# A change to a kernel

A Trainium2 kernel in raw Bass. Each change is traced through the code before it is run; then its result is given, and at the end why.

## The inputs

From the reference program:

~~~python
D_MODEL = 1024
BATCH = 1
SEQ = 512
DEPTH = 1
GRID_W = 64
CTX_LEN = 256
GLA_HEADS = 4
GLA_DK = 64
GLA_DV = 128
GLA_WIDTH = GLA_HEADS * GLA_DV
GATE_RANK = 16
GATE_NORMALIZER = 16.0
CHUNK = 64
POOL_WINDOWS = (2, 4, 8, 16)
POOL_GROUP = 128
POOL_WIDTH = POOL_GROUP * len(POOL_WINDOWS)
MIX_WIDTH = GLA_WIDTH + POOL_WIDTH
Q_COLS = GLA_HEADS * GLA_DK
K_COLS = GLA_HEADS * GLA_DK
V_COLS = GLA_WIDTH
G_COLS = GLA_WIDTH
A_COLS = 2 * GATE_RANK
P_COLS = POOL_WIDTH
OFF_K = Q_COLS
OFF_V = OFF_K + K_COLS
OFF_G = OFF_V + V_COLS
OFF_A = OFF_G + G_COLS
OFF_P = OFF_A + A_COLS
IN_COLS = OFF_P + P_COLS
N_GROUPS = 4
EXPERTS_PER_GROUP = 8
N_EXPERTS = N_GROUPS * EXPERTS_PER_GROUP
TOP_K_INNER = 2
D_EXPERT = 256
EPS = 1e-6
DEPTH_2 = 2
N_A_LAYERS = DEPTH_2 // 2
N_B_LAYERS = DEPTH_2 - N_A_LAYERS
GDN_HEADS = 8
GDN_DK = 128
GDN_DV = 128
GDN_KDIM = GDN_HEADS * GDN_DK
GDN_VDIM = GDN_HEADS * GDN_DV
QKV_DIM = 2 * GDN_KDIM + GDN_VDIM
CONV_WIDTH = 4
SB_HEADS = 8
def setup_inputs(seed=0):
    out = dict(first_inputs(seed))
    for name, value in second_inputs(seed + 1).items():
        if name != "x":
            out[name + "_2"] = value
    return out
def setup_inputs(seed=0):
    import zlib
    import numpy as np
    out = dict(_drawn_inputs(seed))
    spreads = {}
    factors = {'attn_norm_2': 5.377,
     'ffn_norm_2': 5.193,
     'gdn_o_gain_2': 8.0,
     'kv_norm_2': 23.134,
     'k_gain_2': 22.888,
     'sb_q_gain_2': 26.708}
    for name, (base, spread) in spreads.items():
        noise = np.random.default_rng([zlib.crc32(name.encode()), seed]).standard_normal(out[name].shape)
        drawn = base * np.exp(spread * noise) if base else spread * noise
        out[name] = __import__('jax').numpy.asarray(drawn.astype(out[name].dtype))
    for name, factor in factors.items():
        out[name] = (out[name] * factor).astype(out[name].dtype)
    return out
~~~

## The kernel

This version passes the check below. Parts that the changes do not touch are left out, as marked.

~~~python
from contextlib import ExitStack
import numpy as np
import concourse.bass as bass
from concourse import mybir
F32 = mybir.dt.float32
U8 = mybir.dt.uint8
F32R = mybir.dt.float32r
ALU = mybir.AluOpType
ACT = mybir.ActivationFunctionType
AX = mybir.AxisListType
P = 128
D = 1024
KT = D // P
T = 512
TT = T // P
CTX = 256
TA = T + CTX
EPS = 1e-6
SLOTS = 8
NEXP = 32
FF = 2816
FT = FF // P
HEADS = 8
GRID_W = 64
ROWS = T // GRID_W
WINDOWS = (2, 4, 8, 16)
LEVELS = 6
# ... lines 28 to 37 left out
        self.at, n = {}, 0
# ... lines 39 to 47 left out
TABLES = Cols([("ident", P), ("ones", P), ("fold", 2), ("hot", 15), ("incl", P), ("strict", P), ("after", P),
# ... lines 49 to 78 left out
        count = [np.clip(np.arange(n) + hi + 1, 0, n) - np.clip(np.arange(n) - lo, 0, n) for n in (ROWS, GRID_W)]
# ... lines 80 to 88 left out
    blocks, at = [], {}
# ... lines 90 to 101 left out
def flat(ap):
    return ap.rearrange("p a n -> p (a n)")
def program(nc, xT, ctxT, stream, experts, small, params, heads8, wdec, table, windows, outT):
    with ExitStack() as ctx:
        home = {}
# ... lines 107 to 110 left out
        def over(name, shape, dt, below, skip=0):
            return nc.alloc_sbuf_tensor_at(name, shape, dt, offset=home[below] + skip)
        live = []
        def sem(name):
            live.append(nc.alloc_semaphore(name))
            return live[-1]
# ... lines 117 to 122 left out
        ring = sb("ring", [P, SLOTS, 1024])
        ring_lo = over("ring_lo", [P, SLOTS, 1024], F32R, "ring")
        res = sb("res", [P, KT, T])
        hn = sb("hn", [P, KT, T])
        par = sb("par", [P, PARAMS.n])
        tab = sb("tab", [P, TABLES.n])
# ... lines 129 to 131 left out
        ps = ctx.enter_context(nc.psum_tensor("ps", [P, 8, 512], F32))
# ... lines 133 to 137 left out
        ones = tab[:, TABLES["ones"]]
        def col(name, i=0):
            a = PARAMS.at[name][0] + i
            return par[:, a:a + 1]
        block_in = [kept_sem(f"block_in{s}") for s in range(SLOTS)]
        blocks_done = kept_sem("blocks_done")
# ... lines 144 to 199 left out
        def norm(name, src, dst, gain, shift=None, n=T, also=None, loads=None):
# ... lines 201 to 237 left out
        def three(pe, out, w_hi, w_lo, a_hi, a_lo, start, stop):
            pe.matmul(out, w_hi, a_hi, start=start, stop=False)
            pe.matmul(out, w_lo, a_hi, start=False, stop=False)
            return pe.matmul(out, w_hi, a_lo, start=False, stop=stop)
# ... lines 242 to 249 left out
        mix = sb("mix", [P, KT, T], on=mixed)
# ... lines 251 to 258 left out
        SS = sb("SS", [P, 4, 12, P], on=gla)
# ... lines 260 to 266 left out
        h_hi, h_lo = over("h_hi", [P, KT, T], F32R, "SS"), over("h_lo", [P, KT, T], F32R, "hn")
# ... lines 268 to 270 left out
        w_hi, cum = over("in_whi", [P, 2, 1024], F32R, "kstT"), over("cum", [P, TA], F32, "kstT", 8192)
# ... lines 272 to 274 left out
        FIRST = TABLES["hot"].stop
# ... lines 276 to 281 left out
        cs_zero, cs_ready, squared, summed, root, row_kept, mod_turned, mod_ready, gready = (
            sem(n) for n in ("cs_zero", "cs_ready", "squared", "summed", "root", "row_kept", "mod_turned", "mod_ready",
                             "gready"))
        c_squared, c_summed, c_root = (sem(n) for n in ("c_squared", "c_summed", "c_root"))
        x2_in, folded = sem("x2_in"), sem("x_folded")
        h_scaled, h_rounded, h_split, c_scaled, c_rounded, c_split = (
            sem(n) for n in ("h_scaled", "h_rounded", "h_split", "c_scaled", "c_rounded", "c_split"))
        wd_zero, wd_in, wa_rounded, wa_split, w_rounded, w_split = (
            sem(n) for n in ("wd_zero", "wd_in", "wa_rounded", "wa_split", "in_w_rounded", "in_w_split"))
# ... lines 291 to 659 left out
        TILES, STEPS, AHEAD = (4, 5, 0, 3, 1, 2), 11, 3
# ... lines 661 to 664 left out
        sq = over("o_squares", [P, 4, T], F32, "kT")
# ... lines 666 to 675 left out
        OUT_BANK, WIN_BANK, MIX_BANK = (4, 4, 6, 6), (6, 6, 6, 4), (1, 4, 5, 1)
# ... lines 677 to 884 left out
                def gate(t):
                    ve.wait_ge(o_sq, t + 1)
                    ve.scalar_tensor_tensor(oT[:, :, tile_of(t)], oT[:, :, tile_of(t)], col("gla"), gs[:, :, tile_of(t)],
                                            ALU.mult, ALU.mult).then_inc(o_gated, 1)
# ... lines 889 to 923 left out
        def fast_project_out(name, act_in, first_block, gate, next_block, meanwhile=None, places=None):
# ... lines 925 to 931 left out
                    sem(f"{name}_{n}") for n in ("a_rounded", "a_split", "w_rounded", "used", "added"))
# ... lines 933 to 951 left out
                        def round_block(n):
                            b = first_block + n
                            act.wait_ge(block_in[b % SLOTS], 16 * (b // SLOTS + 1))
                            if n >= 2:
                                act.wait_ge(used, n - 1)
                            act.activation(w_hi[:, n % 2, :], ring[:, b % SLOTS, :], ACT.Copy).then_inc(w_rounded, 1)
# ... lines 958 to 964 left out
                        def rest_of_block(n):
                            ve.wait_ge(w_rounded, n + 1)
                            ve.tensor_tensor(w_lo[:, n % 2, :], ring[:, (first_block + n) % SLOTS, :],
                                             w_hi[:, n % 2, :].bitcast(F32), ALU.subtract).then_inc(blocks_done, 1)
# ... lines 969 to 1020 left out
        one = sb("one", [P, 8, TT, 1], on=moe)
# ... lines 1022 to 1048 left out
            sem(f"o_{n}") for n in ("a_rounded", "a_split", "w_rounded", "used", "added"))
# ... lines 1050 to 1064 left out
        sg = sb("sg", [P, 2, 256], on=moe)
# ... lines 1066 to 1315 left out
                def round_block(n):
                    b = BO + n
                    act.wait_ge(block_in[b % SLOTS], 16 * (b // SLOTS + 1))
                    if n >= 2:
                        act.wait_ge(o_used, n - 1)
                    act.activation(o_whi[:, n % 2, :], ring[:, b % SLOTS, :], ACT.Copy).then_inc(o_w_rounded, 1)
# ... lines 1322 to 1435 left out
                def rest_of_block(n):
                    ve.wait_ge(o_w_rounded, n + 1)
                    ve.tensor_tensor(o_wlo[:, n % 2, :], ring[:, (BO + n) % SLOTS, :],
                                     o_whi[:, n % 2, :].bitcast(F32), ALU.subtract).then_inc(blocks_done, 1)
# ... lines 1440 to 1626 left out
        Q = sb("Q", [P, HEADS, T], on=gdn)
        K = sb("K", [P, HEADS, T], on=gdn)
        Z = sb("Z", [P, HEADS, T], on=gdn)
# ... lines 1630 to 1639 left out
        sq = hctx[:, :, :].rearrange("p (u j b) t -> p u j (b t)", u=2, j=2)
        rs = sb("g_rs", [P, 2, 2, T], on=st)
# ... lines 1642 to 1644 left out
        relay, h_rounded, h_split, w_rounded, w_split = (
            sem(n) for n in ("g_relay", "g_h_rounded", "g_h_split", "g_w_rounded", "g_w_split"))
        merged, x_ready, squared_x, mean_sum, rooted_x, inverted_x, inv_out, fin_kept, scaled_x = (
            sem(f"j_{n}") for n in ("merged", "x_ready", "squared", "mean_sum", "rooted",
                                    "inverted", "inv_out", "fin_kept", "scaled"))
# ... lines 1650 to 1653 left out
        (gated_z, conv_step, conved, silued, squared, summed, mean_read, rooted, qk_step, qk_done) = (
            [sem(f"g_{n}{u}") for u in range(2)] for n in
            ("gated_z", "conv_step", "conved", "silued", "squared", "summed", "mean_read", "rooted",
             "qk_step", "qk_done"))
        with nc.Block() as block:
# ... lines 1659 to 1769 left out
                def rest_of_block(t, n):
                    pool.wait_ge(w_rounded, t * 8 + n + 1)
                    s = (BG + n) % SLOTS
                    pool.tensor_tensor(ring_lo[:, s, :], ring[:, s, :], g_w[:, n % 4, :].bitcast(F32), ALU.subtract
                                       ).then_inc(w_split, 1)
# ... lines 1775 to 1787 left out
            def _(act):
                def round_block(t, n):
                    s = (BG + n) % SLOTS
                    act.wait_ge(block_in[s], t * 16 + 16 * ((BG + n) // SLOTS + 1))
                    act.activation(g_w[:, n % 4, :], ring[:, s, :], ACT.Copy).then_inc(w_rounded, 1)
# ... lines 1793 to 1806 left out
                def round_x(t):
                    act.wait_ge(scaled_x, 8 * t + 8)
                    act.activation(inv_fin[:, t * P:(t + 1) * P], ps[:, 6 + t % 2, P:2 * P], ACT.Copy
                                   ).then_inc(fin_kept, 1)
                    for h in range(2):
                        act.activation(part(g_hi, t, h), part(hn, t, h), ACT.Copy).then_inc(h_rounded, 1)
# ... lines 1813 to 1973 left out
        KD = sb("KD", [P, HEADS, T], on=gdn)
# ... lines 1975 to 1985 left out
        S = {n: [sem(f"i_{n}{u}") for u in range(2)] for n in names}
# ... lines 1987 to 1996 left out
        with nc.Block() as block:
# ... lines 1998 to 2015 left out
            def _(pe):
# ... lines 2017 to 2054 left out
                def level(p, lv):
                    last = lv == LEVELS
# ... lines 2057 to 2187 left out
            def _(ve):
# ... lines 2189 to 2204 left out
                def read_products(p, u):
                    at = aT2[p % 2][:, u, :]
# ... lines 2207 to 2210 left out
                    ve.tensor_tensor(at, ps[:, 4 * u, :], at, ALU.mult).then_inc(S["dve"][u], 1)
# ... lines 2212 to 2247 left out
                for part in (difference, decays, read_products, first_level):
                    for u in range(2):
                        part(0, u)
# ... lines 2251 to 2278 left out
                            keep_kd(p + 1, 0)
                        if more and lv == 6:
                            keep_kd(p + 1, 1)
        st.close()
        retire()
        st = gdn.enter_context(ExitStack())
        St = sb("St", [P, HEADS, P], on=st)
        vn = sb("vn", [P, HEADS, P], on=st)
        nrm = sb("on_rows", [P, P], on=st)
        eps = sb("on_eps", [P, 1], on=st)
        sqb, tz = (hctx[:, :, :].rearrange("p a b -> p (a b)")[:, n * D:(n + 1) * D].rearrange("p (h t) -> p h t", t=P)
                   for n in range(2))
        w_hi, w_lo = over("t_whi", [P, 2, 1024], F32R, "KD"), over("t_wlo", [P, 2, 1024], F32R, "KD", 8192)
        a_hi, a_lo = over("gdnout_ahi", [P, KT, T], F32R, "K"), over("gdnout_alo", [P, KT, T], F32R, "Q")
        BGO = STREAM["gdnout"].start
        hot = TABLES["hot"].start + 7
        s_zero, ws_done, vn_done, so_done, sd_done, o_squared, o_kept2 = (
            [sem(f"{n}{g}") for g in range(2)]
            for n in ("s_zero", "ws_done", "vn_done", "so_done", "sd_done", "o_squared", "o_kept2"))
        s_next = [sem(f"s_next{g}") for g in range(2)]
        eps_set, n_sum, n_root, n_inv, a_done, w_rounded, used, added = (
            sem(f"on_{n}") for n in ("eps_set", "sum", "root", "inv", "a_done", "w_rounded", "used", "added"))
        n_back, z_scaled, x_ready, x_rounded, x_split = (
            [sem(f"on_{n}{g}") for g in range(2)] for n in ("back", "z_scaled", "x_ready", "x_rounded", "x_split"))
        def hs(g):
            return slice(4 * g, 4 * g + 4)
        def chunk(n):
            return slice(n * P, (n + 1) * P)
        def four_heads(x):
            return x.rearrange("p (h e) -> p h e", h=4)
        t_places = (over("t_hhi", [P, KT, T], F32R, "St"), over("t_hlo", [P, KT, T], F32R, "Z"),
                    over("t_act", [P, FT, T], F32, "mix"), over("t_sq", [P, KT, T], F32, "hn"),
                    over("t_rs", [P, T], F32, "St", 16384), over("t_ahi", [P, 2, T], F32R, "St", 18432),
                    over("t_alo", [P, 2, T], F32R, "St", 22528))
        PLACES = (4, 5, 6, 7, 0, 1, 2, 3)
        class Part:
            def __init__(self, **made):
                self.tensor, self.scalar, self.vector, self.gpsimd = (
# ... lines 2317 to 2497 stand in the diff
                                     ).then_inc(added, 1)
                    if beside is not None and n:
                        beside(ve, n - 1)
            return Part(tensor=tensor, scalar=scalar, vector=vector, gpsimd=gpsimd, scalar_beside=scalar_beside,
                        vector_beside=vector_beside, signals=(row_done, last_row, added))
        def last_heads(row_done, last_row, came):
            (copied, squared, summed, mean_read, rooted, inverted, normed, v_kept, h_rounded, h_split, w_rounded,
             used) = (sem(f"sb_{n}") for n in ("copied", "squared", "summed", "mean_read", "rooted", "inverted",
                                               "normed", "v_kept", "h_rounded", "h_split", "w_rounded", "used"))
            x_squared, x_added, x_summed, x_mean_read, x_eps_set, x_column, x_rooted = (
                sem(f"sb_x_{n}") for n in ("squared", "added", "summed", "mean_read", "eps_set", "column", "rooted"))
            h_hi, h_lo = t_places[0:2]
            kv_hi = over("t_kvhi", [P, KT, T], F32R, "mix")
            dead = home["tab"] + 4 * TABLES["level"].start
            kv_lo = over("t_kvlo", [P, KT, T], F32R, "tab", -(-(dead - 128) // 256) * 256 + 128 - home["tab"])
            sq_x = K
            x_mean = over("sb_mean", [P, T], F32, "St", 16384)
            x_eps = over("sb_eps", [P, 2, T], F32, "St", 18432)
            x_diag = over("sb_diag", [P, TT, P], F32, "St", 22528)
            x_inv = over("sb_inv", [P, TT, 1], F32, "St", 24576)
            sq = hctx[:, :, :].rearrange("p (j b) t -> p j (b t)", b=2)
            roots = [t_places[3][:, n, :] for n in range(8)]
            B2 = STREAM["sbq"].start
            TILES, BLOCKS = 2 * HEADS, 2 * HEADS + KT
            sums_after = {5: range(0, 4), 9: range(4, 8), 13: range(8, 12), 15: range(12, 16)}
            def bank(n):
                return ps[:, PLACES[n % 8], :]
            def tensor(pe):
                def sums(g):
                    for j in range(4):
                        pe.wait_ge(copied, 4 * g + j + 1)
                        pe.wait_ge(squared, 4 * g + j + 1)
                        pe.matmul(bank(4 * g + j), ones, sq[:, j, :], start=True, stop=True
                                  ).then_inc(summed, 1)
                for n in range(TILES):
                    g, j = n // 4, n % 4
                    if j == 2 and g:
# ... lines 2535 to 2540 left out
                    x_hi, x_lo = (h_hi, h_lo) if n < HEADS else (kv_hi, kv_lo)
                    for i, k in enumerate(PLACES if n == 0 else range(KT)):
                        c = slice(k * P, (k + 1) * P)
                        if n in (0, HEADS):
                            pe.wait_ge(h_split, n + i + 1)
                        m = three(pe, bank(n), w_hi[:, n % 2, c], w_lo[:, n % 2, c],
                                  x_hi[:, k, :], x_lo[:, k, :], i == 0, i == KT - 1)
                    m.then_inc(used, 1)
                    if n == 2:
                        pe.wait_ge(x_added, KT - 1)
                        pe.matmul(bank(7), ones, sq_x[:, 0, :], start=True, stop=True).then_inc(x_summed, 1)
                sums(TILES // 4 - 1)
                pe.wait_ge(mean_read, TILES)
                for k in range(KT):
                    pe.wait_ge(blocks_done, B2 + TILES + k + 1)
                    for n in range(8):
                        t, c = n // 2, slice((n % 2) * 512, (n % 2) * 512 + 512)
                        tokens = slice(t * P, (t + 1) * P)
                        m = three(pe, ps[:, n, :], kv_hi[:, k, tokens], kv_lo[:, k, tokens],
                                  w_hi[:, k % 2, c], w_lo[:, k % 2, c], k == 0, k == KT - 1)
                    m.then_inc(used, 1)
            def gpsimd(pool):
                pool.wait_ge(blocks_done, B2)
                for n in range(2):
                    pool.wait_ge(w_rounded, n + 1)
# ... lines 2566 to 2573 left out
            def round_block(act, n):
                s = (B2 + n) % SLOTS
                act.wait_ge(block_in[s], 16 * ((B2 + n) // SLOTS + 1))
                if n == 0:
                    act.wait_ge(row_done, FT - 1)
                if n == 1:
                    act.wait_ge(last_row, KT)
                act.activation(w_hi[:, n % 2, :], ring[:, s, :], ACT.Copy).then_inc(w_rounded, 1)
            def round_tile(act, n):
                k = PLACES[n]
                act.wait_ge(came, n + 1)
                act.activation(h_hi[:, k, :], res[:, k, :], ACT.Copy, scale=col("attn", KT + k)).then_inc(h_rounded, 1)
            def scalar(act):
                def round_kv(part):
                    for k in part:
                        act.activation(kv_hi[:, k, :], res[:, k, :], ACT.Copy, scale=col("kvn", k)
                                       ).then_inc(h_rounded, 1)
                def root(n):
# ... lines 2592 to 2597 left out
                for k in range(KT):
                    act.activation(sq_x[:, k, :], res[:, k, :], ACT.Square).then_inc(x_squared, 1)
                for n in range(BLOCKS):
                    act.wait_ge(used, n + 1)
                    g, j = n // 4, n % 4
                    if n < TILES:
                        dst = (Q if g < 2 else K)[:, n % HEADS, :]
                        act.activation(dst, bank(n), ACT.Copy).then_inc(copied, 1)
# ... lines 2606 to 2609 left out
                    if n < TILES:
                        if g:
                            act.wait_ge(summed, 4 * (g - 1) + j + 1)
                        act.activation(sq[:, j, :], bank(n), ACT.Square).then_inc(squared, 1)
# ... lines 2614 to 2621 left out
            def rest_of_tile(ve, n):
                k = PLACES[n]
                ve.wait_ge(h_rounded, n + 1)
                ve.scalar_tensor_tensor(h_lo[:, k, :], res[:, k, :], col("attn", KT + k), h_hi[:, k, :].bitcast(F32),
                                        ALU.mult, ALU.subtract).then_inc(h_split, 1)
            def vector(ve):
# ... lines 2628 to 2644 left out
                def rest_of_block(n):
                    ve.wait_ge(w_rounded, n + 1)
                    ve.tensor_tensor(w_lo[:, n % 2, :], ring[:, (B2 + n) % SLOTS, :], w_hi[:, n % 2, :].bitcast(F32),
                                     ALU.subtract).then_inc(blocks_done, 1)
                def normalise(n):
                    dst, gain = (Q, col("qgain")) if n < HEADS else (K, col("kgain"))
# ... lines 2651 to 2657 left out
                for n in range(BLOCKS):
# ... lines 2659 to 2668 left out
                    for m in sums_after.get(n, ()):
# ... lines 2670 to 2672 left out
                        which = 0 if m < HEADS else 1
# ... lines 2674 to 2685 left out
        with nc.Block() as block:
# ... lines 2687 to 2752 left out
            def _(ve):
# ... lines 2754 to 2778 left out
                def rest_of_block(n):
                    ve.wait_ge(w_rounded, n + 1)
                    ve.tensor_tensor(w_lo[:, n % 2, :], ring[:, (BGO + n) % SLOTS, :],
                                     w_hi[:, n % 2, :].bitcast(F32), ALU.subtract).then_inc(blocks_done, 1)
# ... lines 2783 to 2796 left out
                last = TT - 1
# ... lines 2798 to 2833 left out
            def _(act):
                def round_block(n):
                    b = BGO + n
                    act.wait_ge(block_in[b % SLOTS], 16 * (b // SLOTS + 1))
                    if n >= 2:
                        act.wait_ge(used, n - 1)
                    act.activation(w_hi[:, n % 2, :], ring[:, b % SLOTS, :], ACT.Copy).then_inc(w_rounded, 1)
                def round_x(n):
                    for g in range(2):
                        act.wait_ge(x_ready[g], n + 1)
                        act.activation(a_hi[:, hs(g), chunk(n)], Q[:, hs(g), chunk(n)], ACT.Copy
                                       ).then_inc(x_rounded[g], 1)
# ... lines 2846 to 2875 left out
        SIDE = ((512, 384), (1024, 256), (896, P))
# ... lines 2877 to 2888 left out
        with nc.Block() as block:
            @block.tensor
            def _(pe):
                def scores(h):
# ... lines 2893 to 2895 left out
                    for a in range(TT):
                        own = slice(a * P, (a + 1) * P)
                        pe.matmul(z[:, own], K[:, h, own], Q[:, h, own], start=a == 0, stop=False,
                                  skip_group_check=True)
                        if a < TT - 1:
                            at, wide = SIDE[a]
                            pe.matmul(z[:, at:at + wide], K[:, h, own], Q[:, h, T - wide:T], start=a < 2, stop=False,
                                      skip_group_check=True)
# ... lines 2904 to 2907 left out
                def rests(h):
                    z = packed_ps(h)
                    def take(x):
                        def one(out, w, at, wide):
# ... lines 2912 to 2925 left out
                def values(h):
# ... lines 2927 to 2930 left out
                    for a in range(TT):
                        own = slice(a * P, (a + 1) * P)
                        m = pe.matmul(out[:, own], V[:, a, h, :], att[:, h % 2, own], start=a == 0, stop=False,
                                      skip_group_check=True)
                        if a < TT - 1:
                            at, wide = SIDE[a]
# ... lines 2937 to 2948 left out
            def _(act):
# ... lines 2950 to 2960 left out
                def weights(h):
                    act.wait_ge(rest_done, h + 1)
                    if h >= 2:
                        act.wait_ge(o_done, h - 1)
                    act.activation(att[:, h % 2, :], packed_ps(h), ACT.Exp).then_inc(att_done, 1)
# ... lines 2966 to 2997 left out
        a_hi, a_lo = over("sbout_ahi", [P, KT, T], F32R, "mix"), over("sbout_alo", [P, KT, T], F32R, "K")
        BSO = STREAM["sbout"].start
        a_rounded, a_split, w_rounded, used, added, stored = (
            sem(f"sbout_{n}") for n in ("a_rounded", "a_split", "w_rounded", "used", "added", "stored"))
        ff1 = feed_forward(1, used, added)
        with nc.Block() as block:
# ... lines 3004 to 3027 left out
            def _(act):
                def round_block(n):
                    b = BSO + n
                    act.wait_ge(block_in[b % SLOTS], 16 * (b // SLOTS + 1))
                    if n >= 2:
                        act.wait_ge(used, n - 1)
                    act.activation(w_hi[:, n % 2, :], ring[:, b % SLOTS, :], ACT.Copy).then_inc(w_rounded, 1)
# ... lines 3035 to 3044 left out
                def rest_of_block(n):
                    ve.wait_ge(w_rounded, n + 1)
                    ve.tensor_tensor(w_lo[:, n % 2, :], ring[:, (BSO + n) % SLOTS, :], w_hi[:, n % 2, :].bitcast(F32),
                                     ALU.subtract).then_inc(blocks_done, 1)
# ... lines 3049 to 3114 left out
~~~

## The check

Each version is built for the chip and then run in the instruction-level simulator with its race detector on. The run must end, and the outputs must be finite and agree with the reference within bounds. A version can fail by a data race, a semaphore race, a deadlock, NaN or inf, wrong values, a read of memory that it has not written, or a refusal by the build. The simulator fills memory that was never written with NaN and refuses most reads of bytes that still belong to an earlier tile. The race detector takes semaphore waits and drains, with what follows from them, as order. Queue order serves between TensorE's matmuls and transposes, except in the row-tile case below; on another engine it does not order a compute instruction's write after an earlier compute instruction's read, whatever the distance. It also counts as data races, when nothing orders them, two engines on one PSUM bank and 32-partition quadrant, reads included; two matmuls from different row tiles of one tiling mode into one bank and quadrant; and two Pool instructions in which different Q7 cores both read or both write the same 16 partitions, the cores being counted from each operand's start partition. A wait on an engine's compute instruction covers its earlier compute instructions. Most reads of SBUF or PSUM bytes last written under another tensor's name are refused, padding included.

## Change 1, to the kernel above

~~~diff
--- before.py
+++ after.py
@@ -2317,181 +2317,370 @@
                     made[n] for n in ("tensor", "scalar", "vector", "gpsimd"))
                 self.scalar_beside, self.vector_beside = made.get("scalar_beside"), made.get("vector_beside")
                 self.signals = made["signals"]
+        HT = T // 2
+        x_first = (over("s_xhi", [P, 4, 4, HT], F32R, "St"), over("s_xlo", [P, 4, 4, HT], F32R, "Z"))
+        x_more = over("s_xmore", [P, 4, 4, HT], F32R, "tab",
+                      -(-(home["tab"] + 4 * TABLES["level"].start - 128) // 256) * 256 + 128 - home["tab"])
+        x_last = over("s_xlast", [P, 2, 4, HT], F32R, "St", 18432)
+        s_w = (over("s_wfirst", [P, 4, 2, 512], F32R, "hn"), over("s_wlast", [P, 3, 2, 512], F32R, "KD"))
+        x_raw = (over("s_xraw", [P, 4, 4, HT], F32, "Z"), over("s_xlraw", [P, 2, 4, HT], F32, "St", 18432),
+                 over("s_xmraw", [P, 4, 4, HT], F32, "tab",
+                      -(-(home["tab"] + 4 * TABLES["level"].start - 128) // 256) * 256 + 128 - home["tab"]))
+        s_raw = (over("s_wfraw", [P, 4, 2, 512], F32, "hn"), over("s_wlraw", [P, 3, 2, 512], F32, "KD"))
+        d_w = over("d_w", [P, 2, 2, 1024], F32R, "hn")
+        s_v = over("s_v", [P, 3, HT], F32, "mix", 4 * FT * T)
         def feed_forward(layer, came_used, came):
-            h_hi, h_lo, act_, sq, rs, a_hi, a_lo = t_places
+            act_, rs, a_hi, a_lo = (t_places[n] for n in (2, 4, 5, 6))
             sg = hctx[:, :, :].rearrange("p (a b) t -> p a (b t)", b=2)
             B0 = STREAM[f"gu{layer}"].start
             B1 = STREAM[f"down{layer}"].start
-            names = ("h_rounded", "h_split", "squared", "added_up", "summed", "root", "w_rounded", "tile_done",
+            names = ("x_ready", "x_formed", "x_rounded", "x_split", "squared", "added_up", "summed", "root",
+                     "formed", "w_rounded", "w_split", "product", "p_copied", "v_made", "u_made", "g_made",
                      "g_scaled", "silu", "u_scaled", "act_ready", "a_rounded", "a_split", "row_done", "last_row",
                      "added")
-            (h_rounded, h_split, squared, added_up, summed, root, w_rounded, tile_done, g_scaled, silu_done,
-             u_scaled, act_ready, a_rounded, a_split, row_done, last_row, added) = (
-                sem(f"ff_{n}{layer}") for n in names)
-            FIRST, TURN = 2, 4
-            turns = (FT - FIRST) // TURN
+            (x_ready, x_formed, x_rounded, x_split, squared, added_up, summed, root,
+             formed, w_rounded, w_split, product, p_copied, v_made, u_made, g_made,
+             g_scaled, silu_done, u_scaled, act_ready, a_rounded, a_split, row_done, last_row,
+             added) = (sem(f"ff_{n}{layer}") for n in names)
+            TURN = 4
+            turns = (FT - 2) // TURN
+            A11, A21S, S2, S3, A12, S4, A22 = range(7)
+            BANKS = (0, 1, 2, 3, 0, 1, 3)
+            X_SPLIT = (1, 4, 5, 6, 7, 8, 9)
+            p1, q_sum, w_sum = (s_v[:, n, :] for n in range(3))
+            def at(count, i, each):
+                return count if i is None else i * (TURN * each) + count
+            def w_of(o, rest):
+                return s_w[0][:, o, rest, :] if o < 4 else s_w[1][:, o - 4, rest, :]
+            def x_hi(o):
+                return x_first[0][:, o, :, :] if o < 4 else x_more[:, o - 4, :, :]
+            def x_lo(o):
+                return x_first[1][:, o, :, :] if o < 4 else x_last[:, o - 4, :, :] if o < 6 else x_more[:, 3, :, :]
+            def x_of(o):
+                return x_raw[0][:, o, :, :] if o < 4 else x_raw[1][:, o - 4, :, :] if o < 6 else x_raw[2][:, 3, :, :]
+            def raw_w(o):
+                return s_raw[0][:, o, 1, :] if o < 4 else s_raw[1][:, o - 4, 1, :]
+            def out_of(p, o):
+                return ps[:, 4 - 4 * (p % 2) + BANKS[o], 0:HT]
+            def block(n, which, i):
+                b = B0 + 2 * n + which
+                return b % SLOTS, at(16 * (b // SLOTS + 1), i, 4)
+            def weights(n, which, half):
+                return ring[:, (B0 + 2 * n + which) % SLOTS, half * 512:(half + 1) * 512]
             def tensor(pe):
-                def tile(j, bank, i=None):
-                    ahead = 0 if i is None else i * 2 * TURN
-                    pe.wait_ge(blocks_done, ahead + B0 + j + 1)
-                    for k in range(KT):
-                        if j == 0:
-                            pe.wait_ge(h_split, k + 1)
+                def times(p, o, i=None):
+                    if o == 0:
+                        pe.wait_ge(act_ready, at(p + 3, i, 1))
+                    if o in (0, 1):
+                        pe.wait_ge(w_split, at(6 * p + o + 1, i, 6))
+                    if o == 2:
+                        pe.wait_ge(w_split, at(6 * p + 5, i, 6))
+                    if o == 4:
+                        pe.wait_ge(p_copied, at(p + 1, i, 1))
+                    if o == 5:
+                        pe.wait_ge(w_split, at(6 * p + 6, i, 6))
+                        pe.wait_ge(v_made, at(2 * p + 2, i, 2))
+                    if o == 6:
+                        pe.wait_ge(blocks_done, at(B0 + 2 * p + 2, i, 2))
+                        pe.wait_ge(u_made, at(2 * p + 1, i, 2))
+                    for k in range(4):
                         c = slice(k * P, (k + 1) * P)
-                        m = three(pe, ps[:, bank, :], w_hi[:, j % 2, c], w_lo[:, j % 2, c],
-                                  h_hi[:, k, :], h_lo[:, k, :], k == 0, k == KT - 1)
-                    m.then_inc(tile_done, 1)
-                for j in range(3):
-                    tile(j, j)
-                pe.wait_ge(added_up, KT - 1)
-                pe.matmul(ps[:, 7, :], ones, sq[:, 0, :], start=True, stop=True).then_inc(summed, 1)
-                tile(3, 3)
+                        for last, w, x in ((0, 0, x_hi(o)), (0, 1, x_hi(o)), (1, 0, x_lo(o))):
+                            m = pe.matmul(out_of(p, o), w_of(o, w)[:, c], x[:, k, :], start=k == 0 and o < 4 and w < 1
+                                          and not last, stop=k == 3 and last == 1, skip_group_check=o >= 4)
+                    m.then_inc(product, 1)
+                for o in range(7):
+                    pe.wait_ge(x_split, X_SPLIT[o])
+                    times(0, o)
+                    if o == 1:
+                        pe.wait_ge(added_up, KT - 1)
+                        pe.matmul(ps[:, 3, :], ones, sg[:, 0, :], start=True, stop=True).then_inc(summed, 1)
                 with pe.Fori(0, turns) as i:
                     for q in range(TURN):
-                        p = FIRST + q
-                        pe.wait_ge(act_ready, i * TURN + p + 1)
-                        if q == 1:
+                        if q == 0:
                             pe.wait_ge(root, 1)
-                        for half in range(2):
-                            tile(2 * p + half, 2 * (p % 4) + half, i)
+                        for o in range(7):
+                            times(1 + q, o, i)
+                for o in range(7):
+                    times(FT - 1, o)
                 for f in range(FT):
                     pe.wait_ge(blocks_done, B1 + f + 1)
                     pe.wait_ge(a_split, f + 1)
                     for n in PLACES:
                         if f == 0:
-                            pe.wait_ge(act_ready, 4 + (FT - 2 if n >= 4 else FT - 1 if n < 2 else FT))
+                            pe.wait_ge(act_ready, 4 + (FT - 1 if n >= 4 else FT))
                         c = slice(n * P, (n + 1) * P)
-                        m = three(pe, ps[:, n, :], w_hi[:, f % 2, c], w_lo[:, f % 2, c],
+                        m = three(pe, ps[:, n, :], d_w[:, f % 2, 0, c], d_w[:, f % 2, 1, c],
                                   a_hi[:, f % 2, :], a_lo[:, f % 2, :], f == 0, f == FT - 1)
                         if f == FT - 1:
                             m.then_inc(last_row, 1)
                     if f < FT - 1:
                         m.then_inc(row_done, 1)
-            def round_block(act, j, i=None):
-                b = B0 + j
-                s, v = b % SLOTS, 16 * (b // SLOTS + 1)
-                act.wait_ge(block_in[s], v if i is None else i * 16 + v)
-                if j < 2:
-                    act.wait_ge(came_used, KT - 1 + j)
-                elif j >= 2 * FT + 2:
-                    act.wait_ge(row_done, j - 2 * FT - 1)
+            def round_down(act, f):
+                b = B1 + f
+                act.wait_ge(block_in[b % SLOTS], 16 * (b // SLOTS + 1))
+                if f < 2:
+                    act.wait_ge(product, 7 * (FT - 1) + 2 * f + 2)
                 else:
-                    act.wait_ge(tile_done, (0 if i is None else i * 2 * TURN) + j - 1)
-                act.activation(w_hi[:, j % 2, :], ring[:, s, :], ACT.Copy).then_inc(w_rounded, 1)
-            def rest_of_block(ve, j, i=None):
-                ve.wait_ge(w_rounded, (0 if i is None else i * 2 * TURN) + j + 1)
-                ve.tensor_tensor(w_lo[:, j % 2, :], ring[:, (B0 + j) % SLOTS, :], w_hi[:, j % 2, :].bitcast(F32),
+                    act.wait_ge(row_done, f - 1)
+                act.activation(d_w[:, f % 2, 0, :], ring[:, b % SLOTS, :], ACT.Copy).then_inc(w_rounded, 1)
+            def rest_of_down(ve, f):
+                ve.wait_ge(w_rounded, 7 * FT + f + 1)
+                ve.tensor_tensor(d_w[:, f % 2, 1, :], ring[:, (B1 + f) % SLOTS, :], d_w[:, f % 2, 0, :].bitcast(F32),
                                  ALU.subtract).then_inc(blocks_done, 1)
             def round_row(act, f):
                 if f >= 2:
                     act.wait_ge(row_done, f - 1)
+                else:
+                    act.wait_ge(product, 7 * (FT - 1) + S4 + 1)
                 act.wait_ge(act_ready, 4 + f + 1)
                 act.activation(a_hi[:, f % 2, :], act_[:, f, :], ACT.Copy).then_inc(a_rounded, 1)
             def rest_of_row(ve, f):
                 ve.wait_ge(a_rounded, f + 1)
                 ve.tensor_tensor(a_lo[:, f % 2, :], act_[:, f, :], a_hi[:, f % 2, :].bitcast(F32),
                                  ALU.subtract).then_inc(a_split, 1)
-            def round_tile(act, k):
+            def raw_of(k):
+                return x_raw[0][:, 0:4:3, k, :] if k < 4 else x_raw[1][:, 0:2, k - 4, :]
+            def scale_tile(act, k):
                 act.wait_ge(came, k + 1)
-                act.activation(h_hi[:, k, :], res[:, k, :], ACT.Copy, scale=col("ffn", 8 * layer + k)
-                               ).then_inc(h_rounded, 1)
+                gain = col("ffn", 8 * layer + k)
+                act.activation(raw_of(k), res[:, k, :].rearrange("p (h t) -> p h t", h=2), ACT.Copy, scale=gain
+                               ).then_inc(x_ready, 1)
+                if k < 4:
+                    act.activation(x_hi(0)[:, k, :], res[:, k, 0:HT], ACT.Copy, scale=gain).then_inc(x_rounded, 1)
             def square_tile(act, k):
-                act.activation(sq[:, k, :], res[:, k, :], ACT.Square).then_inc(squared, 1)
+                if k >= 4:
+                    act.wait_ge(added_up, k - 3)
+                act.activation(sg[:, k and 1 + (k - 1) % 3, :], res[:, k, :], ACT.Square).then_inc(squared, 1)
             def scalar_beside(act, n):
-                round_tile(act, n)
+                scale_tile(act, n)
                 square_tile(act, n)
+            def round_w(act, n, o, i=None):
+                if o == A11:
+                    act.wait_ge(block_in[block(n, 0, i)[0]], block(n, 0, i)[1])
+                if o in (A21S, S2, S3, S4):
+                    act.wait_ge(formed, at(4 * n + (A21S, S2, S3, S4).index(o) + 1, i, 4))
+                if o in (A11, A12, A22) and n:
+                    act.wait_ge(product, at(7 * (n - 1) + o + 1, i, 7))
+                src = {A11: weights(n, 0, 0), A12: weights(n, 0, 1), A22: weights(n, 1, 1)}.get(o)
+                act.activation(w_of(o, 0), raw_w(o) if src is None else src, ACT.Copy
+                               ).then_inc(w_rounded, 1)
+            def copy_first(act, p, i=None):
+                act.wait_ge(product, at(7 * p + 1, i, 7))
+                act.activation(p1, out_of(p, 0), ACT.Copy).then_inc(p_copied, 1)
+            def gate(act, p, i=None):
+                act.wait_ge(g_scaled, at(2 * p + 2, i, 2))
+                act.activation(sg[:, p % 4, :], sg[:, p % 4, :], ACT.Silu).then_inc(silu_done, 1)
             def scalar(act):
-                def gate(p, i=None):
-                    act.wait_ge(g_scaled, (0 if i is None else i * TURN) + p + 1)
-                    act.activation(sg[:, p % 4, :], sg[:, p % 4, :], ACT.Silu).then_inc(silu_done, 1)
-                round_block(act, 0)
+                def round_x(o, formed_, part=slice(0, 4)):
+                    act.wait_ge(x_formed, formed_)
+                    act.activation(x_hi(o)[:, part, :], x_of(o)[:, part, :], ACT.Copy
+                                   ).then_inc(x_rounded, 1)
+                def one_pair(p, i=None):
+                    copy_first(act, p, i)
+                    for o in range(5):
+                        round_w(act, p + 1, o, i)
+                    gate(act, p, i)
+                    for o in range(5, 7):
+                        round_w(act, p + 1, o, i)
+                for o in range(4):
+                    round_w(act, 0, o)
+                round_x(1, 1)
                 scalar_beside(act, KT - 2)
-                round_block(act, 1)
-                scalar_beside(act, KT - 1)
-                for j in range(2, 5):
-                    round_block(act, j)
+                round_x(2, 2, slice(0, 3))
+                scale_tile(act, KT - 1)
+                round_x(2, 5, slice(3, 4))
+                act.wait_ge(came_used, KT)
+                round_w(act, 0, 4)
+                square_tile(act, KT - 1)
+                round_x(3, 7)
+                copy_first(act, 0)
+                round_w(act, 0, 5)
+                round_x(4, 7)
+                round_w(act, 0, 6)
+                round_x(5, 7)
                 act.wait_ge(root, 1)
                 act.activation(rs[:, :], rs[:, :], ACT.Sqrt).then_inc(root, 1)
-                round_block(act, 5)
-                for p in range(FIRST):
-                    gate(p)
-                for f in range(FIRST):
-                    round_row(act, f)
+                round_x(6, 7)
+                for o in range(5):
+                    round_w(act, 1, o)
+                gate(act, 0)
+                for o in range(5, 7):
+                    round_w(act, 1, o)
                 with act.Fori(0, turns) as i:
                     for q in range(TURN):
-                        p = FIRST + q
-                        gate(p, i)
-                        round_block(act, 2 * p + 2, i)
-                        round_block(act, 2 * p + 3, i)
+                        one_pair(1 + q, i)
+                copy_first(act, FT - 1)
+                for f in range(2):
+                    round_down(act, f)
+                for f in range(2):
+                    round_row(act, f)
+                gate(act, FT - 1)
                 for f in range(1, FT):
-                    if f >= FIRST:
+                    if f >= 2:
                         round_row(act, f)
-                    if f + 1 < FT:
-                        round_block(act, 2 * FT + f + 1)
+                    if f + 1 < FT and f + 1 >= 2:
+                        round_down(act, f + 1)
             def gpsimd(pool):
                 pool.wait_ge(squared, 1)
                 for k in range(1, KT):
                     pool.wait_ge(squared, k + 1)
                     if k > 1:
                         pool.wait_ge(added_up, k - 1)
-                    pool.tensor_tensor(sq[:, 0, :], sq[:, 0, :], sq[:, k, :], ALU.add).then_inc(added_up, 1)
-            def rest_of_tile(ve, k):
-                ve.wait_ge(h_rounded, k + 1)
-                ve.scalar_tensor_tensor(h_lo[:, k, :], res[:, k, :], col("ffn", 8 * layer + k),
-                                        h_hi[:, k, :].bitcast(F32), ALU.mult, ALU.subtract
-                                        ).then_inc(h_split, 1)
+                    pool.tensor_tensor(sg[:, 0, :], sg[:, 0, :], sg[:, 1 + (k - 1) % 3, :], ALU.add
+                                       ).then_inc(added_up, 1)
+            def form_x(ve, out, one, two, part):
+                ve.tensor_tensor(x_of(out)[:, part, :], x_of(one)[:, part, :], x_of(two)[:, part, :], ALU.subtract).then_inc(x_formed, 1)
+            def rest_of_x(ve, o, rounded, part=slice(0, 4)):
+                ve.wait_ge(x_rounded, rounded)
+                ve.tensor_tensor(x_lo(o)[:, part, :], x_of(o)[:, part, :],
+                                 x_hi(o)[:, part, :].bitcast(F32), ALU.subtract).then_inc(x_split, 1)
+            def form(ve, n, o, i=None):
+                place = raw_w(o)
+                if o == A21S:
+                    s, v = block(n, 1, i)
+                    ve.wait_ge(block_in[s], v)
+                    if n:
+                        ve.wait_ge(product, at(7 * (n - 1) + A21S + 1, i, 7))
+                    one, two, op = weights(n, 1, 0), weights(n, 1, 1), ALU.add
+                if o == S2:
+                    ve.wait_ge(formed, at(4 * n + 1, i, 4))
+                    if n:
+                        ve.wait_ge(product, at(7 * (n - 1) + S2 + 1, i, 7))
+                    one, two, op = raw_w(A21S), weights(n, 0, 0), ALU.subtract
+                if o == S3:
+                    if n:
+                        ve.wait_ge(product, at(7 * (n - 1) + S3 + 1, i, 7))
+                    one, two, op = weights(n, 0, 0), weights(n, 1, 0), ALU.subtract
+                if o == S4:
+                    ve.wait_ge(formed, at(4 * n + 2, i, 4))
+                    if n:
+                        ve.wait_ge(product, at(7 * (n - 1) + S4 + 1, i, 7))
+                    one, two, op = weights(n, 0, 1), raw_w(S2), ALU.subtract
+                ve.tensor_tensor(place, one, two, op).then_inc(formed, 1)
+            def rest_of_w(ve, n, o, i=None):
+                src = {A11: weights(n, 0, 0), A12: weights(n, 0, 1), A22: weights(n, 1, 1)}.get(o)
+                ve.wait_ge(w_rounded, at(7 * n + o + 1, i, 7))
+                m = ve.tensor_tensor(w_of(o, 1), raw_w(o) if src is None else src,
+                                     w_of(o, 0).bitcast(F32), ALU.subtract)
+                if o == A22:
+                    m.then_inc(blocks_done, 2)
+                else:
+                    m.then_inc(w_split, 1)
             def vector_beside(ve, n):
-                if n:
-                    rest_of_tile(ve, n - 1)
+                if n == 4:
+                    ve.wait_ge(x_ready, 4)
+                    form_x(ve, 1, 3, 0, slice(0, 4))
+                    rest_of_x(ve, 0, 4)
+                if n == KT - 3:
+                    s, v = block(0, 0, None)
+                    ve.wait_ge(block_in[s], v)
+                    for o in (A21S, S2, S3):
+                        form(ve, 0, o)
+                    for o in (A11, A21S, S3):
+                        rest_of_w(ve, 0, o)
                 if n == KT - 2:
-                    rest_of_block(ve, 0)
+                    ve.wait_ge(x_ready, KT - 1)
+                    ve.wait_ge(x_formed, 1)
+                    form_x(ve, 2, 5, 1, slice(0, 3))
+                    form_x(ve, 3, 5, 3, slice(0, 3))
+                    ve.wait_ge(x_formed, 2)
+                    form_x(ve, 6, 4, 2, slice(0, 3))
+                    rest_of_x(ve, 1, 5, slice(0, 3))
+                    rest_of_x(ve, 2, 6, slice(0, 3))
             def vector(ve, beside=None):
-                def scale_gate(p, i=None):
-                    ve.wait_ge(tile_done, (0 if i is None else i * 2 * TURN) + 2 * p + 1)
-                    ve.tensor_tensor(sg[:, p % 4, :], ps[:, 2 * (p % 4), :], rs[:, :], ALU.mult
+                def row_of(p, i, a, b):
+                    return act_[:, p, a:b] if i is None else flat(act_[:, bass.ds(i * TURN + p, 1), a:b])
+                def first_sums(p, i=None):
+                    ve.wait_ge(p_copied, at(p + 1, i, 1))
+                    ve.wait_ge(product, at(7 * p + 3, i, 7))
+                    ve.tensor_tensor(q_sum, p1, out_of(p, 2), ALU.add).then_inc(v_made, 1)
+                    ve.wait_ge(v_made, at(2 * p + 1, i, 2))
+                    ve.tensor_tensor(w_sum, q_sum, out_of(p, 1), ALU.add).then_inc(v_made, 1)
+                def up_late(p, i=None):
+                    ve.wait_ge(v_made, at(2 * p + 2, i, 2))
+                    ve.wait_ge(product, at(7 * p + 4, i, 7))
+                    ve.tensor_tensor(row_of(p, i, HT, T), w_sum, out_of(p, 3), ALU.add).then_inc(u_made, 1)
+                def gate_early(p, i=None):
+                    ve.wait_ge(product, at(7 * p + 5, i, 7))
+                    ve.tensor_tensor(sg[:, p % 4, 0:HT], out_of(p, 0), rs[:, 0:HT], ALU.mult).then_inc(g_scaled, 1)
+                def gate_late(p, i=None):
+                    ve.wait_ge(product, at(7 * p + 6, i, 7))
+                    ve.tensor_tensor(sg[:, p % 4, HT:T], q_sum, out_of(p, 1), ALU.add).then_inc(g_made, 1)
+                    ve.wait_ge(g_made, at(p + 1, i, 1))
+                    ve.tensor_tensor(sg[:, p % 4, HT:T], sg[:, p % 4, HT:T], rs[:, HT:T], ALU.mult
                                      ).then_inc(g_scaled, 1)
-                def row_of(p, i=None):
-                    return act_[:, p, :] if i is None else flat(act_[:, bass.ds(i * TURN + p, 1), :])
-                def scale_up(p, i=None):
-                    ve.wait_ge(tile_done, (0 if i is None else i * 2 * TURN) + 2 * p + 2)
-                    ve.tensor_tensor(row_of(p, i), ps[:, 2 * (p % 4) + 1, :], rs[:, :], ALU.mult
-                                     ).then_inc(u_scaled, 1)
+                def up_early(p, i=None):
+                    ve.wait_ge(product, at(7 * p + 7, i, 7))
+                    ve.tensor_tensor(row_of(p, i, 0, HT), q_sum, out_of(p, 3), ALU.add).then_inc(u_made, 1)
                 def gated(p, i=None):
-                    ahead = 0 if i is None else i * TURN
-                    ve.wait_ge(silu_done, ahead + p + 1)
-                    ve.wait_ge(u_scaled, ahead + p + 1)
-                    ve.tensor_tensor(row_of(p, i), row_of(p, i), sg[:, p % 4, :], ALU.mult
+                    ve.wait_ge(u_made, at(2 * p + 2, i, 2))
+                    ve.tensor_tensor(row_of(p, i, 0, T), row_of(p, i, 0, T), rs[:, :], ALU.mult).then_inc(u_scaled, 1)
+                    ve.wait_ge(silu_done, at(p + 1, i, 1))
+                    ve.wait_ge(u_scaled, at(p + 1, i, 1))
+                    ve.tensor_tensor(row_of(p, i, 0, T), row_of(p, i, 0, T), sg[:, p % 4, :], ALU.mult
                                      ).then_inc(act_ready, 1)
+                def one_pair(p, i=None):
+                    rest_of_w(ve, p + 1, A11, i)
+                    form(ve, p + 1, A21S, i)
+                    first_sums(p, i)
+                    form(ve, p + 1, S2, i)
+                    rest_of_w(ve, p + 1, A21S, i)
+                    up_late(p, i)
+                    form(ve, p + 1, S3, i)
+                    rest_of_w(ve, p + 1, S3, i)
+                    gate_early(p, i)
+                    rest_of_w(ve, p + 1, A12, i)
+                    gate_late(p, i)
+                    form(ve, p + 1, S4, i)
+                    rest_of_w(ve, p + 1, S2, i)
+                    rest_of_w(ve, p + 1, S4, i)
+                    up_early(p, i)
+                    rest_of_w(ve, p + 1, A22, i)
+                    gated(p, i)
                 ve.sem_inc(act_ready, 4)
-                rest_of_tile(ve, KT - 1)
-                for j in range(1, 5):
-                    rest_of_block(ve, j)
+                last = slice(3, 4)
+                ve.wait_ge(x_ready, KT)
+                form_x(ve, 2, 5, 1, last)
+                ve.wait_ge(x_formed, 5)
+                form_x(ve, 6, 4, 2, last)
+                rest_of_x(ve, 1, 5, last)
+                rest_of_x(ve, 2, 7, last)
+                form_x(ve, 3, 5, 3, last)
+                rest_of_w(ve, 0, A12)
+                form(ve, 0, S4)
+                rest_of_w(ve, 0, S2)
+                rest_of_x(ve, 3, 8)
+                rest_of_w(ve, 0, S4)
+                rest_of_x(ve, 4, 9)
                 ve.wait_ge(summed, 1)
-                ve.tensor_scalar(rs[:, :], ps[:, 7, :], 1.0 / D, EPS, ALU.mult, ALU.add).then_inc(root, 1)
+                ve.tensor_scalar(rs[:, :], ps[:, 3, :], 1.0 / D, EPS, ALU.mult, ALU.add).then_inc(root, 1)
+                rest_of_w(ve, 0, A22)
+                rest_of_x(ve, 5, 10)
+                rest_of_x(ve, 6, 11)
                 ve.wait_ge(root, 2)
                 ve.reciprocal(rs[:, :], rs[:, :]).then_inc(root, 1)
                 ve.wait_ge(root, 3)
-                rest_of_block(ve, 5)
-                for p in range(FIRST):
-                    scale_gate(p)
-                    scale_up(p)
-                for p in range(FIRST):
-                    gated(p)
-                for f in range(FIRST):
-                    rest_of_row(ve, f)
+                one_pair(0)
                 with ve.Fori(0, turns) as i:
                     for q in range(TURN):
-                        p = FIRST + q
-                        scale_gate(p, i)
-                        rest_of_block(ve, 2 * p + 2, i)
-                        scale_up(p, i)
-                        rest_of_block(ve, 2 * p + 3, i)
-                        gated(p, i)
+                        one_pair(1 + q, i)
+                p = FT - 1
+                first_sums(p)
+                up_late(p)
+                for f in range(2):
+                    rest_of_down(ve, f)
+                gate_early(p)
+                gate_late(p)
+                for f in range(2):
+                    rest_of_row(ve, f)
+                up_early(p)
+                gated(p)
                 for f in range(1, FT):
-                    if f >= FIRST:
+                    if f >= 2:
                         rest_of_row(ve, f)
-                    if f + 1 < FT:
-                        rest_of_block(ve, 2 * FT + f + 1)
+                    if f + 1 < FT and f + 1 >= 2:
+                        rest_of_down(ve, f + 1)
                 for n, place in enumerate(PLACES):
                     ve.wait_ge(last_row, n + 1)
                     ve.tensor_tensor(res[:, place, :], ps[:, place, :], res[:, place, :], ALU.add
~~~

### Trace

1. The diff, in order.
- New views: `x_first` (St, Z), `x_more`/`x_mraw` (tab), `x_last`/`x_lraw` (St+18432), `s_w`/`s_raw` (hn, KD), `d_w` (hn), `s_v` (mix). Raw views share addresses with rest views.
- `feed_forward` names: seven products per tile, new semaphores, `BANKS`, `X_SPLIT`, index helpers.
- `tensor`: `times(p, o)` makes seven half-width products in banks 4-4*(p%2)+`BANKS[o]`; the sum of squares goes to bank 3.
- `scalar`: `scale_tile`, `square_tile`, `round_w`, `round_x`, `copy_first`, `gate`, `round_down`.
- `gpsimd`: squares are summed through sg slots 0 and 1 to 3.
- `vector`: `form_x`, `rest_of_x`, `form`, `rest_of_w`, the combining sums, `rest_of_down`.

2. Weight counts. The scalar engine rounds tile 0 in the order A11, A21S, S2, S3, A12, S4, A22, so `w_rounded` is 1 to 7, and `7 * n + o + 1` matches. `w_split` rises in the order A11, A21S, S3, A12, S2, S4. Product 0 waits for 6p+1, product 1 for 6p+2, product 2 for 6p+5 (S2 is fifth), product 5 for 6p+6, and product 6 uses `blocks_done` at B0+2p+2. In a loop trip i the offset is 24i for `w_split`, 28i for `product`, and 8i for `blocks_done`. The counts agree.

3. Tile counts. FT is 22, so turns = (22-2)//4 = 5; tile 0 is peeled, the loop covers 1 to 20, and tile 21 is the tail. On the vector side `one_pair(0)` prepares tile 1, and the last loop trip `one_pair(20)` prepares 21. The scalar engine rounds tile 1 before the loop and 2 to 21 within it. `row_of` with `i * TURN + p`, p from 1 to 4, reaches row 20. These agree.

4. PSUM. Could a bank be rewritten while still read? Tile p uses four banks and p+1 the other four. Product 0 of p waits for `act_ready` at p+3; four of those come from the initial increment, so gated(p-2) is done, and it is later than every read of that half. Product 4 reuses bank 0 after `p_copied`. Product 5 reuses bank 1 after `v_made` 2p+2, and product 6 reuses bank 3 after `u_made` 2p+1. Bank 3 carries the square sum on the odd half, which tile 1 takes over only after `root`≥1 at q==0. Tile 0 uses banks 4 to 7. The loop's banks are closed by those waits.

5. Scratch of `first_sums`. `q_sum` for p+1 is written after `up_early(p)` read it. Between them `gated(p)` waits `u_made` at 2p+2 on the same engine, and that is incremented by `up_early(p)`. The write after read is therefore ordered by a semaphore, so this place holds.

6. The shared raw and rest addresses. `x_raw[0]` is `over("s_xraw", ..., "Z")` and `x_first[1]` is `over("s_xlo", ..., "Z")`, with the same shape and offset. So for o<4 `x_of(o)` and `x_lo(o)` are the same bytes, and `rest_of_x` replaces a raw operand by its rest in place. Does any other instruction still read the raw operand at that point?

7. Run `vector_beside` at n == 4:
`ve.wait_ge(x_ready, 4)`, then `form_x(ve, 1, 3, 0, slice(0, 4))`, which reads `x_of(3)` and `x_of(0)` and increments `x_formed` to 1; then `rest_of_x(ve, 0, 4)`, which waits `x_rounded` 4 and writes `x_lo(0)`, the bytes of `x_of(0)` just read.
What raises `x_rounded` to 4? `scale_tile(act, 3)`, whose only wait is `came`. No wait on `x_formed` stands in that chain, so the count can be 4 before `form_x` has started reading. Both instructions are on the vector engine, whose queue order does not order a write after an earlier read under the check. The Trainium skill's VectorE page describes a drain between ops as a start-to-start gap, not a visibility fence, and the code issues no explicit drain. Nothing orders these two accesses.

8. Could an unseen line separate them? The printed body has the two calls adjacent in one branch, and both helpers are printed completely. No left-out line stands between.

9. The same shape elsewhere in x. At n == KT-2, `form_x(ve, 6, 4, 2, slice(0, 3))` reads `x_of(2)`, and `rest_of_x(ve, 2, 6, slice(0, 3))` writes it; `x_rounded` 6 comes from `round_x(2, 2, ...)`, which waits only for `x_formed` 2, while that form is the fourth. By contrast `rest_of_x(ve, 3, 8)` follows `round_x(3, 7)`, which waits `x_formed` 7, so that one is ordered.

10. The same question for the weights. `raw_w(A21S)` and `w_of(A21S, 1)` are the same bytes in hn. `form(0, S2)` reads `raw_w(A21S)` and gives `formed` 2. `rest_of_w(0, A21S)` waits `w_rounded` 2, whose scalar instruction waits only `formed` 1. Likewise `form(S4)` reads `raw_w(S2)` and the next `rest_of_w(S2)` waits `w_rounded` 7n+3, needing only `formed` 4n+2. In `one_pair` both pairs repeat for every tile with no closing wait.

11. Remaining places. The ring is released by A22's `blocks_done` increment of 2 on the vector engine, after its earlier reads and after `w_rounded` 7n+7 covers the scalar reads. The squares' slots in sg are protected: `square_tile(k)` for k≥4 waits `added_up` k-3, which is the sum that used the slot three earlier. `round_down` for f<2 waits for products 1 and 3 of the last tile, which frees hn's o=0,1 and o=2,3 respectively, matching `d_w[:, f]` of 8192 bytes. No deadlock shows in the traced order.

12. Weighing. The arithmetic and handshakes between engines agree. The in-place rests overwrite raw operands that an earlier vector instruction reads, with no semaphore from that reader; the first met is `form_x(1, 3, 0)` against `rest_of_x(0, 4)`, and it is present on every schedule. The expected result is a data race report on the vector engine in SBUF, in the bytes at Z.

Verdict before the run: it fails with a data race (chance of passing: 12 in 100).

### Result

The version passed the check.

## Why change 1 passed

A near version failed with a data race:

~~~text
PsumBankConflict: PSUM bank conflict (core 0): PE WRITE(ps) and the earlier Activation READ(ps) both use PSUM bank 0, partitions 0-31, and nothing orders them: the earlier instruction is Activation instruction #662 and engine PE is only synchronized with Activation instructions through #660.
Prior Instruction I-12056 : ACT Activation wait:S[ff_product0]>=1 out=[dt.float32@s_v_8453_set:[[768, 128], [1, 256]]] in=[dt.float32@ps_set:[[4096, 128], [1, 256]], 0, 1, 0] func=ActivationFunctionType.Copy  update:S[ff_p_copied0]++1
[cut]
~~~

From that version to this one (the hunks that bear on the fault; 4 others are left out):

~~~diff
--- before.py
+++ after.py
@@ -2346,5 +2346,5 @@
             turns = (FT - 2) // TURN
             A11, A21S, S2, S3, A12, S4, A22 = range(7)
-            TILES = ((0, 0), (1, 0), (0, 1), (1, 1), (0, 0), (1, 0), (1, 1))
+            BANKS = (0, 1, 2, 3, 0, 1, 3)
             X_SPLIT = (1, 4, 5, 6, 7, 8, 9)
             p1, q_sum, w_sum = (s_v[:, n, :] for n in range(3))
@@ -2362,6 +2362,5 @@
                 return s_raw[0][:, o, 1, :] if o < 4 else s_raw[1][:, o - 4, 1, :]
             def out_of(p, o):
-                b, h = TILES[o]
-                return ps[:, 2 * (p % 4) + b, h * HT:(h + 1) * HT]
+                return ps[:, 4 - 4 * (p % 2) + BANKS[o], 0:HT]
             def block(n, which, i):
                 b = B0 + 2 * n + which
@@ -2372,5 +2371,5 @@
                 def times(p, o, i=None):
                     if o == 0:
-                        pe.wait_ge(act_ready, at(p + 1, i, 1))
+                        pe.wait_ge(act_ready, at(p + 3, i, 1))
                     if o in (0, 1):
                         pe.wait_ge(w_split, at(6 * p + o + 1, i, 6))
~~~

The easiest place to break is PSUM: the scalar engine copies product 0 while TensorE goes on with the same tile.

The near version used `2 * (p % 4) + b` with halves from `TILES`, so products 0 and 2 of tile 0 shared bank 0. `copy_first` waited for a `product` count of 1, which product 0 gives, and read that bank. The write in the message is likely product 2, because its waits do not include `p_copied`; that wait stands only at `o == 4`. Disjoint columns do not help: the message and the Trainium skill's PSUM page both count by bank and 32-partition quadrant.

Now `BANKS = (0, 1, 2, 3, 0, 1, 3)` gives products 0 to 3 a bank each. Products 4, 5 and 6 return to banks 0, 1 and 3 of their half behind `p_copied`, `v_made` and `u_made`. Tiles alternate halves, so `act_ready` rises to `p + 3`, which means tile p-2 has been gated. For tile 0 the initial increment of 4 covers it.

By that page, if the near version started its products as the printed matmul does, `first_mm` in product 2 would also have cleared bank 0's bits before product 4 accumulated there. That is not run.

On a chip. No chip run of this version is shown, and a pass in the simulator leaves that open.

The trace in hindsight. Step 7 went wrong. It found `form_x(ve, 1, 3, 0, slice(0, 4))` before `rest_of_x(ve, 0, 4)` with no semaphore between, which is true, and took that as a race the check would report. The run reported none.

What it did not weigh is that the later instruction reads the very bytes it overwrites: `x_lo(o)` and `x_of(o)` are one place, walked in one order. The pairs of steps 9 and 10 have the same shape, so their findings fall too. Where the writer does not read the old bytes, as with `q_sum`, the printed code has a wait, which step 5 found; that contrast was the sign. Likely the check does not report such an in-place update, though no message shows it, and the stated rule for other engines read literally would forbid it. The passing version contains all these pairs.

Step 4 had the decisive PSUM waits right, and step 12 granted that the handshakes between engines agree; its forecast of a race rested on steps 7, 9 and 10 alone and falls with them.

To carry over. When products of one tile are placed in PSUM, check that no bank holds one being read while another is being written, even in other columns. An in-place update that rereads what an earlier instruction of the same engine read is weaker ground for a forecast than that.
